# A change to a kernel

A Trainium2 kernel in raw Bass. Each change is traced through the code before it is run; then its result is given, and at the end why.

## The inputs

From the reference program:

~~~python
D_MODEL = 2048
BATCH = 1
SEQ = 256
DEPTH = 1
MIX_WIDTH = D_MODEL
POOL_WIDTH = MIX_WIDTH // 2
POOL_WINDOWS = (2, 4, 8, 16)
POOL_GROUP = POOL_WIDTH // len(POOL_WINDOWS)
ATTN_WIDTH = MIX_WIDTH - POOL_WIDTH
HEAD_DIM = 128
N_HEADS = ATTN_WIDTH // HEAD_DIM
DILATED_PATTERNS = ((128, 1), (512, 4), (2048, 16))
MAX_WINDOW = max(w for w, _ in DILATED_PATTERNS)
Q_BLOCK = 128
IN_WIDTH = POOL_WIDTH + 3 * ATTN_WIDTH
D_FF = 4 * D_MODEL
NORM_EPS = 1e-6
N_BRANCH = 4
BRANCH_WIDTH = 512
EPS = 1e-6
N_MOD = 6
DA_HEADS = 4
DA_QK_DIM = 64
DA_V_DIM = 128
N_BUCKETS = 32
MAX_DISTANCE = 128
ML_HEADS = 4
ML_DIM = 128
ML_CONV = 4
GLA_HEADS = 4
GLA_DK = 64
GLA_DV = 128
GLA_RANK = 16
GLA_TAU = 16.0
CHUNK = 64
S5_CH = 16
S5_GROUPS = BRANCH_WIDTH // S5_CH
S5_STATE = 64
FFN_HIDDEN = -(-(8 * D_MODEL) // (3 * 256)) * 256
DA_QK_W = DA_HEADS * 2 * DA_QK_DIM
DA_V_W = DA_HEADS * DA_V_DIM
ML_W = ML_HEADS * ML_DIM
GLA_K_W = GLA_HEADS * GLA_DK
GLA_V_W = GLA_HEADS * GLA_DV
def setup_inputs(seed=0):
    out = dict(first_inputs(seed))
    for name, value in second_inputs(seed + 1).items():
        if name != "x":
            out[name + "_2"] = value
    return out
def setup_inputs(seed=0):
    import zlib
    import numpy as np
    out = dict(_drawn_inputs(seed))
    spreads = {}
    factors = {'ada_b_2': 3.315,
     'norm_g_2': 7.569,
     'gla_ba_2': 6.012,
     's5_a_re_2': 64.0,
     's5_a_im_2': 64.0,
     's5_log_dt_2': 64.0,
     's5_b_re_2': 64.0,
     's5_b_im_2': 64.0,
     's5_c_re_2': 64.0,
     's5_c_im_2': 64.0,
     's5_glu_b_2': 64.0,
     'b_gate_2': 36.443,
     'rel_bias_2': 7.784}
    for name, (base, spread) in spreads.items():
        noise = np.random.default_rng([zlib.crc32(name.encode()), seed]).standard_normal(out[name].shape)
        drawn = base * np.exp(spread * noise) if base else spread * noise
        out[name] = __import__('jax').numpy.asarray(drawn.astype(out[name].dtype))
    for name, factor in factors.items():
        out[name] = (out[name] * factor).astype(out[name].dtype)
    return out
~~~

## The kernel

This version passes the check below. Parts that the changes do not touch are left out, as marked.

~~~python
from contextlib import ExitStack
import numpy as np
import concourse.bass as bass
from concourse import mybir
F32 = mybir.dt.float32
F32R = mybir.dt.float32r
ALU = mybir.AluOpType
ACT = mybir.ActivationFunctionType
AX_X = mybir.AxisListType.X
P = 128
S = 256
D = 2048
KT = D // P
TT = S // P
EPS = 1e-6
NEG = -1e30
UK = 2
COLS = 512
FT = COLS // P
RAW = 4
LEAD = 4
UA = KT // UK
UB = FT // UK
D_FF = 4 * D
FFN = 5632
MLP_SUPER = D_FF // COLS
FFN_SUPER = FFN // COLS
R_IN, R_OUT, R_MLP, R_IN2, R_GATE, R_OUT2, R_FFN = 0, 8, 12, 44, 56, 76, 80
H_IN, H_OUT, H_MLP, H_IN2, H_GATE, H_OUT2, H_FFN = 0, 4, 6, 46, 52, 68, 70
# ... lines 30 to 42 left out
BR_HEADS = 4
# ... lines 44 to 62 left out
ADA_COLS = 768
ADA_F = ADA_COLS // P
ADA_GROUPS = 6 * D // ADA_COLS
ADA_RING = 4
ADA_ACC, ADA_SLOTS = 56, 59
G_IN, G_OUT, G_MLP, G_IN2, G_GATE, G_OUT2 = 0, 2, 4, 12, 13, 15
# ... lines 69 to 74 left out
CW = P + S
# ... lines 76 to 97 left out
X_PIECES = ((0, 2), (2, 4), (4, 8), (8, 16))
# ... lines 99 to 111 left out
def shape_constants():
# ... lines 113 to 136 left out
    exact = N_BUCKETS // 2
    large = exact + (np.log(np.maximum(n, 1) / exact) / np.log(MAX_DISTANCE / exact) * (N_BUCKETS - exact)).astype(int)
    bucket = np.where(n < exact, n, np.minimum(large, N_BUCKETS - 1))
    for i in range(384):
        if n[i] >= 0:
            c["rowsel"][64 + bucket[i], i] = 1.0
        else:
            c["rowsel"][64 + N_BUCKETS, i] = NEG
# ... lines 145 to 151 stand in the diff
hn_var hn_std m_conv m_silu m_absz m_log m_rows m_bc m_BT m_qk m_vT_psum m_vT m_A m_E m_S m_ST_psum m_ST m_out_psum
m_out m_sig g_z_psum g_z g_absz g_log g_arg g_exp g_qk g_att_psum g_att_read g_vT_psum g_vT g_att g_x_copied
g_out_psum g_out g_sig s_dt s_trig s_sin s_pow s_table s_pad s_turned s_BT s_bu_psum s_bu s_x s_cpad s_cturned s_CT
s_y_psum s_y s_z s_glu_psum s_glu x_normed x_parked x_back op_hi sig_free merged_hi merged_ready res_ready stored
act_chain dve_chain pool_chain scratch_out rows_ready inverse_ready cleared""".split()
def two_blocks(nc, a, consts, columns, x_by_dim, s5_in, out):
    ctx = ExitStack()
    def sb(name, shape, dt=F32):
        return ctx.enter_context(nc.sbuf_tensor(name, shape, dt))
    sem = {n: ctx.enter_context(nc.semaphore(n)) for n in SEMS}
# ... lines 162 to 164 left out
    drained = [sem["drained0"], sem["drained1"]]
# ... lines 166 to 168 left out
    hop_hi = sb("hop_hi_part", [P, KT, S], F32R)
    hop_lo = sb("hop_lo_part", [P, KT, S], F32R)
# ... lines 171 to 173 left out
    w_hi = sb("w_hi", [P, LEAD, UK, COLS], F32R)
    w_lo = sb("w_lo", [P, LEAD, UK, COLS], F32R)
# ... lines 176 to 180 left out
    mod = sb("mod", [P, 6 * KT])
    gains = sb("gains", [P, P])
    gain5, gain6, gain7, gain8 = (gains[:, i * KT:(i + 1) * KT] for i in range(1, 5))
    gain_rows = arena[:, 71, 0:P]
    sums = sb("token_sums", [P, 6, TT, 4])
    tok_var, tok_guess, tok_inv = (sb(n, [P, 6 * TT]) for n in ("tok_var", "tok_guess", "tok_inv"))
# ... lines 187 to 205 left out
    PS = [ctx.enter_context(nc.psum_tensor(f"ps{i}", [P, 512], F32)) for i in range(8)]
    SETS = [(PS[0], PS[1]), (PS[2], PS[3])]
    def C(name, rows=P, lo=0, n=None):
        at, w = CONST[name]
        return const[0:rows, at + lo:at + (w if n is None else lo + n)]
    def vec(name, i=0, n=1):
        g, r, k = VEC[name]
        return vecs[:, g * P + r + i:g * P + r + i + n]
    def T(t, n=None):
        return arena[:, t, :] if n is None else arena[:, t:t + n, :]
    def flat(ap):
        return ap.rearrange("p a b -> p (a b)")
    ident = C("ident")
# ... lines 219 to 227 left out
    def span(t, off, n):
        return arena[:, :, :].rearrange("p a b -> p (a b)")[:, t * S + off:t * S + off + n]
    x_tok = flat(x[:, :, :]).rearrange("p (t d) -> p t d", t=TT)
    def tok(t, n):
        return span(t, 0, TT * n).rearrange("p (t d) -> p t d", t=TT)
    def part(c):
        return slice(c * COLS, (c + 1) * COLS)
    HID_TOK, SILU_TOK, PROD_TOK = tok(0, COLS), tok(16, COLS), tok(20, COLS)
    Y_TOK, SCALED_TOK = tok(32, D), tok(0, D)
# ... lines 237 to 242 stand in the diff
    def units(w):
        return w.rearrange("(q k p) n -> q p k n", p=P, k=UK)
    w_in, w_out, w_up, w_down = (units(a[n][0]) for n in ("w_in", "w_out", "w_up", "w_down"))
    w_in2, w_out2, w_ffn_in, w_ffn_out = (units(a[n][0]) for n in ("w_in_2", "w_out_2", "ffn_w_in_2", "ffn_w_out_2"))
    w_gate = a["w_gate_2"][0].rearrange("i (q k p) n -> i q p k n", p=P, k=UK)
    w_branch = a["w_branch_2"][0].rearrange("i (q k p) n -> i q p k n", p=P, k=UK)
    ada_w = a["ada_w_2"][0].rearrange("(k p) n -> k p n", p=P)
# ... lines 250 to 252 left out
    HOP = {0: 0, 1: 16, 2: 24, 3: 32, 5: 48, 7: 64}
    TURNED = {3: 0, 5: 4, 7: 8}
# ... lines 255 to 257 left out
    def _(sp):
        def load_x(i):
            k0, k1 = X_PIECES[i]
            sp.dma_start(T(XT + k0, k1 - k0), x_by_dim[:, k0:k1]).then_inc(x_in[i], 16)
        def load_tokens(c):
            sp.dma_start(x_tok[:, :, part(c)],
                         a["x"][0][:, part(c)].rearrange("(t p) d -> p t d", p=P)).then_inc(sem["tokens_in"], 16)
        def load(R, j, src, cond=True):
            if cond:
                sp.wait_ge(sem["lo_ready"], R * 8 + (j - RAW + 1))
            sp.dma_start(w_raw[:, j % RAW], src).then_inc(raw_landed[j % RAW], 16)
        def ada(slots, j, g, col):
            for i, u in enumerate(slots):
                if u + ADA_AHEAD == j:
# ... lines 272 to 275 left out
                    sp.dma_start(span(ADA_SLOTS, (k % ADA_RING) * ADA_COLS, ADA_COLS),
                                 ada_w[k, :, col(i // KT)]).then_inc(ada_landed[k % ADA_RING], 16)
# ... lines 278 to 302 left out
        with sp.Fori(0, MLP_SUPER // 2 - 1) as i:
            ada_col = sp.snap(i * ADA_COLS + G_MLP * ADA_COLS)
            cols = [sp.snap(i * (2 * COLS) + (1 + par) * COLS) for par in range(2)]
            rows = [sp.snap(i * (2 * UB) + k) for k in range(2 * UB)]
# ... lines 307 to 323 left out
        for c in range(12):
            for q in range(UA):
                ada(ADA_ONE, UA * c + q, G_IN2, ada_cols(G_IN2))
                if c == 3:
                    sp.wait_ge(sem["lo_ready"], (R_IN2 + 3) * 8 + q - RAW + 1)
# ... lines 329 to 333 left out
                else:
                    col = c * COLS if c < 3 else (c - 1) * COLS if c < 8 else COL_GLA + (c - 8) * COLS
                    col = COL_S5 if c == 11 else col
# ... lines 337 to 347 left out
        for q in range(2 * UA):
            col = 0 if q < UA else FFN
            load(R_FFN, q, w_ffn_in[q % UA, :, :, col:col + COLS])
        with sp.Fori(0, FFN_SUPER - 1) as c:
            ca = sp.snap(c * COLS + COLS)
            cg = sp.snap(c * COLS + (FFN + COLS))
            rows = [sp.snap(c * UB + k) for k in range(UB)]
# ... lines 355 to 363 left out
        for c in range(4):
            for t in range(TT):
                sp.wait_ge(sem["res_ready"], 4 + TT * c + t + 1)
                sp.dma_start(out[0, t * P:(t + 1) * P, part(c)], LAST_TOK[:, t, part(c)]).then_inc(sem["stored"], 16)
        sp.wait_ge(sem["stored"], 16 * 8)
    @block.tensor
    def _(pe):
        def mm(o, w, r, start=True, stop=True):
            return nc.tensor.matmul(o, w, r, start=start, stop=stop, skip_group_check=True)
        def unit(R, j, s, hi, lo, k0, first, last, ftiles=FT):
            pe.wait_ge(sem["lo_ready"], R * 8 + (j + 1))
            slot = j % LEAD
# ... lines 376 to 382 left out
            m.then_inc(sem["unit_done"], 1)
        def early_unit(j, s, last):
# ... lines 385 to 387 left out
            slot = j % LEAD
# ... lines 389 to 393 left out
            pe.wait_ge(sem["lo_ready"], R_IN * 8 + (j + 1))
            for f in range(FT):
                o, cols = place(f)
                for k in range(UK):
                    m = mm(o, w_lo[:, slot, k, cols], hop_hi[:, UK * j + k], start=False, stop=last and k == UK - 1)
            m.then_inc(sem["unit_done"], 1)
        def token_unit(R, j, s, hi, lo, k0, first, last):
            pe.wait_ge(sem["lo_ready"], R * 8 + (j + 1))
            slot = j % LEAD
            for k in range(UK):
                for t in range(TT):
                    o, rows = SETS[s][t][:], slice(t * P, (t + 1) * P)
                    mm(o, hi[:, k0 + k, rows], w_hi[:, slot, k, :], start=first and k == 0, stop=False)
# ... lines 407 to 412 stand in the diff
                if ready:
                    ready(q)
                unit(R, j0 + q, s, hi, lo, UK * q, q == 0, q == nu - 1, ftiles)
                if between:
                    between(j0 + q)
        def token_chunk(R, j0, H, s, hi=hop_hi, lo=hop_lo, nu=UA, ready=None, between=None):
            pe.wait_ge(drained[s], H + 1)
            for q in range(nu):
                if ready:
                    ready(q)
                token_unit(R, j0 + q, s, hi, lo, UK * q, q == 0, q == nu - 1)
                if between:
                    between(j0 + q)
# ... lines 426 to 432 left out
        def normed(n):
            return lambda q: pe.wait_ge(sem["hop_ready"], (HOP[1] if n == 2 else HOP[n]) + UK * (q + 1))
        def turn_chunk(n, c, src, banks):
            for f in range(FT):
                for t in range(TT):
                    m = nc.tensor.transpose(PS[banks[f // 2]][:, ((f % 2) * TT + t) * P:((f % 2) * TT + t + 1) * P],
                                            src[:, t, c * COLS + f * P:c * COLS + (f + 1) * P], ident)
            m.then_inc(sem["x_turned"], 1)
# ... lines 441 to 461 left out
        def modulation(used):
            pe.wait_ge(sem["ada_used"], used)
            for f in range(ADA_F):
                m = mm(PS[7][:, f:f + 1], span(ADA_ACC, f * P, P), ones[:, 0:1])
            m.then_inc(sem["mod_psum"], 1)
        def stored(p):
            pe.wait_ge(drained[p % 2], H_IN + p // 2 + 2)
# ... lines 469 to 483 left out
                m.then_inc(sem["inv_psum"], 1)
# ... lines 485 to 518 left out
                        pe.wait_ge(sem["mod_ready"], G_IN + 1)
# ... lines 520 to 528 left out
                pe.wait_ge(sem["mod_ready"], G_IN + 2)
# ... lines 530 to 540 left out
        def last_heads(u):
# ... lines 542 to 557 left out
            for c in range(3):
                if u == OUT_LAST[c] + 2:
                    pe.wait_ge(drained[c % 2], H_OUT + c // 2 + 2)
# ... lines 561 to 563 left out
                    else:
                        pe.wait_ge(sem["xT_ready"], TURNED[3] + c)
# ... lines 566 to 571 left out
        for j, (c, q) in enumerate(OUT_ORDER):
            if q == 0:
                pe.wait_ge(drained[c % 2], H_OUT + c // 2 + 1)
# ... lines 575 to 578 left out
        def down(R, j0, H, s0, par, ready, between=None):
            pe.wait_ge(sem["hid_ready"], ready)
# ... lines 581 to 583 left out
        def last_rows(q):
            if q == 3:
                pe.wait_ge(drained[1], H_MLP + 1)
                pe.wait_ge(sem["xT_ready"], TURNED[3] + 3)
# ... lines 588 to 594 left out
        token_chunk(R_MLP, 0, H_MLP, 0, ready=last_rows)
        with pe.Fori(0, MLP_SUPER // 2 - 1) as i:
            R, H = R_MLP + 1 + 4 * i, H_MLP + 5 * i
# ... lines 598 to 601 left out
            down(R, 8, H + 1, 0, 0, 2 * i + 1, between=turn_at(11, 2 * i + 1))
            token_chunk(R, 16, H + 3, 0)
            down(R, 24, H + 3, 1, 1, 2 * i + 2, between=group_sum)
        R, H = R_MLP + 29, H_MLP + 35
        token_chunk(R, 0, H, 1, between=turn_at(3, MLP_SUPER - 2))
        down(R, 8, H + 1, 0, 0, MLP_SUPER - 1, between=turn_at(11, MLP_SUPER - 1))
        def last_group(u):
            if u == 21:
                modulation((G_MLP + MLP_SUPER // 2) * KT)
        down(R, 16, H + 3, 0, 1, MLP_SUPER, between=last_group)
        def turn_scaled(n, c):
            banks = ((4, 5), (6, 7))[c % 2]
# ... lines 614 to 620 stand in the diff
                    turn_scaled(n, q // 2 + 1)
                normed(n)(q)
            return steps
        pe.wait_ge(sem["hid_ready"], MLP_SUPER)
        pe.wait_ge(sem["mod_ready"], G_IN2)
        turn_scaled(5, 0)
        def turn_gain(bank):
            nc.tensor.transpose(PS[bank][:, 0:P], gains[:], ident).then_inc(sem["gain_turned"], 1)
        def gain_steps(u):
            if u == 12:
                pe.wait_ge(sem["gain_ready"], 1)
                pe.wait_ge(sem["xT_ready"], TURNED[5] + 4)
                turn_gain(4)
        for c in range(4):
            chunk(R_IN2, UA * c, H_IN2 + c // 2, c % 2, ftiles=1 if c == 3 else FT, ready=scaled_rows(5) if c == 0 else None,
                  between=gain_steps)
        modulation((G_IN2 + 1) * KT)
        def attention_steps(h):
            def steps(u):
                q = u % UA
                if q == 0:
                    for c in range(2):
                        pe.wait_ge(drained[c], H_IN2 + 3 - c)
                    if h >= 1:
                        pe.wait_ge(sem["d_masked"], 2 * h)
                    else:
                        pe.wait_ge(sem["gain_rows"], 1)
# ... lines 648 to 659 left out
                if q == 5:
                    if h == 0:
                        pe.wait_ge(sem["mod_ready"], G_IN2 + 1)
# ... lines 663 to 720 left out
        def gla_steps(u):
# ... lines 722 to 727 left out
            if u % 4 == 2 and u // 4 < GLA_STEPS:
# ... lines 729 to 734 left out
                q0, k0 = (28, 30) if level == 0 else (44, 46)
                for h in range(BR_HEADS):
                    rows = slice(64 * (h % 2), 64 * (h % 2) + 64)
# ... lines 738 to 797 left out
        def last_steps(u):
# ... lines 799 to 807 left out
            for g in range(2):
                if u == ADA_GATE[KT * g + KT - 1] + 2:
                    modulation((G_GATE + g + 1) * KT)
        for i in range(4):
            R, H = R_GATE + 5 * i, H_GATE + 4 * i
            steps = (gla_steps, lambda u: s5_steps(u // 20, u % 20), lambda u: s5_steps(2 + u // 20, u % 20), last_steps)[i]
            for n in range(4):
                chunk(R, 10 * n, H + n, 0, between=steps)
                if n == 0:
                    pe.wait_ge(sem["hid_ready"], i + (MLP_SUPER + 1))
                chunk(R, 10 * n + UA, H + n, 1, hid_hi[:, 0], hid_lo[:, 0], UB, between=steps)
        def mix_sums(u):
            if u == 26:
# ... lines 821 to 838 stand in the diff
                    turn_hidden(PROD_TOK, m + base, drained[1], H + 2)
            return steps
        def ffn_step(R, H, at, par, m):
            token_chunk(R, at, H, 0, between=product_turn(at + 3, m, H - 1))
            token_chunk(R, at + UA, H, 1)
            down(R, at + 16, H + 1, 0, par, m + (base + 1))
        PAIRS = FFN_SUPER // 2 - 1
        with pe.Fori(0, PAIRS) as i:
            for par in range(2):
                ffn_step(R_FFN + 2 + 6 * i, H_FFN + 1 + 6 * i + 3 * par, 24 * par, par, 2 * i + par)
        R, H = R_FFN + 2 + 6 * PAIRS, H_FFN + 1 + 6 * PAIRS
# ... lines 850 to 855 left out
    def _(act):
        def copy(o, i, scale=1.0):
            return nc.scalar.activation(o, i, ACT.Copy, scale=scale)
        def split(R, j, first=False, cols=COLS):
            act.wait_ge(raw_landed[j % RAW], (R * (8 // RAW) + j // RAW) * 16 + 16)
            if not first:
                act.wait_ge(sem["unit_done"], R * 8 + (j - LEAD + 1))
            copy(w_hi[:, j % LEAD, :, 0:cols], w_raw[:, j % RAW, :, 0:cols]).then_inc(sem["hi_ready"], 1)
        def halves(ap):
            return ap.rearrange("p (a b) -> p a b", a=2)
        def store_chunk(s, tile):
            for b in range(2):
                m = copy(arena[:, tile(2 * b), :], halves(SETS[s][b][:]))
            m.then_inc(drained[s], 1)
        def squares(n, g, src):
            nc.scalar.activation(T(NORM_SQ[n] + 4 * g, 4), T(src + 4 * g, 4), ACT.Square).then_inc(sem["sq_ready"], 1)
        def token_square(i, c, src, spare):
            for t in range(TT):
                m = nc.scalar.activation(span(spare, t * COLS, COLS), src[:, t, part(c)], ACT.Square, accum_out=sums[:, i, t, c:c + 1])
            return m
        def token_guess(k, i, n=1):
            act.wait_ge(sem["tok_var"], k)
            cols = slice(TT * i, TT * (i + n))
            inverse_root(tok_guess[:, cols], tok_var[:, cols]).then_inc(sem["tok_guess"], 1)
        def evict_turned(n, c, banks, scale, bias=None):
            act.wait_ge(sem["x_turned"], TURNED[n] + c + 1)
# ... lines 882 to 888 left out
            m.then_inc(sem["xT_ready"], 1)
        chained = [0]
        def then(ins):
            chained[0] += 1
            ins.then_inc(sem["act_chain"], 1)
            act.wait_ge(sem["act_chain"], chained[0])
        def inverse_root(o, v):
            return nc.scalar.activation(o, v, ACT.Abs_reciprocal_sqrt)
        def norm(n):
            guess(n)
            for k in range(NORM_TILES[n]):
                act.wait_ge(sem["normed"], NORMED[n] + k + 1)
                copy(hop_hi[:, NORM_DST[n] + k], T(NORM_T[n] + k)).then_inc(sem["hop_hi"], 1)
        def hi_pair(n, b):
            act.wait_ge(sem["xT_ready"], TURNED[n] + b // 2 + 1)
            copy(hop_hi[:, 2 * b:2 * b + 2], T(XT + 2 * b, 2)).then_inc(sem["hop_hi"], 2)
        def turned_rows(n, c, scale, bias):
            evict_turned(n, c, ((4, 5), (6, 7))[c % 2], scale, bias)
            hi_pair(n, 2 * c)
            hi_pair(n, 2 * c + 1)
        def guess(n):
            act.wait_ge(sem["var_ready"], n)
            inverse_root(std[:], var[:]).then_inc(sem["std_ready"], 1)
# ... lines 912 to 920 left out
            m.then_inc(sem["hop_hi"], 2)
            if b < LEAD:
                split(0, b, first=True)
        def first_mixer(u):
# ... lines 925 to 931 left out
                    m.then_inc(sem["tok_sums"], 1)
# ... lines 933 to 942 left out
            for h in range(HEADS):
# ... lines 944 to 946 left out
                if u == SCORES_AT[h] + 1:
                    act.wait_ge(sem["a_negmax"], h + 1)
                    e = span(46, CW * (h % 2), CW)
                    for qt, cols in enumerate((slice(0, P), slice(P, CW))):
                        m = nc.scalar.activation(e[:, cols], e[:, cols], ACT.Exp, scale=A_SCALE,
                                                 bias=st[:, h % 2, 2 + qt:3 + qt])
# ... lines 953 to 961 left out
            for i, first in enumerate((0, 2)):
                if u == (57, 59)[i]:
                    for g, bank in zip(POOL_ORDER[first:first + 2], ((4, 5), (6, 7))[i]):
                        act.wait_ge(sem["pool_psum"], POOL_ORDER.index(g) + 1)
                        for f in range(2):
                            m = nc.scalar.activation(T(2 * g + f), PS[bank][:, f * S:(f + 1) * S], ACT.Copy,
                                                     scale=vec("pool_scale", 2 * g + f))
# ... lines 969 to 1002 left out
                act.wait_ge(sem["unit_done"], R_OUT * 8 + 3 * UA + b + 1)
# ... lines 1004 to 1021 left out
                token_square(SUM_MLP, 3, x_tok, 40).then_inc(sem["tok_sums"], 1)
# ... lines 1023 to 1042 left out
            act.wait_ge(sem["rows_ready"], c + 1)
# ... lines 1044 to 1054 left out
        both_squares(3).then_inc(sem["tok_sums"], 1)
# ... lines 1056 to 1075 left out
                    copy(gain_rows[32:32 + KT, :], PS[4][32:32 + KT, 0:P]).then_inc(sem["gain_rows"], 1)
# ... lines 1077 to 1092 left out
        rows = BR_HEADS
        for h in range(BR_HEADS):
            c = 4 + h
            for q in range(UA):
# ... lines 1097 to 1100 left out
                if q in (1, 2):
# ... lines 1102 to 1104 left out
                    for qt, cols in enumerate((slice(0, P), slice(P, CW))):
                        i = nc.scalar.activation(e[:, cols], e[:, cols], ACT.Exp, bias=st[:, 0, 2 * m + qt:2 * m + qt + 1],
                                                 accum_out=st[:, 1, 2 * m + qt:2 * m + qt + 1])
# ... lines 1108 to 1209 left out
        def last_steps(u):
# ... lines 1211 to 1213 left out
            if u == 2:
                act.wait_ge(sem["s_glu_psum"], 1)
                for f in range(4):
                    m = nc.scalar.activation(T(28 + f), PS[4 + f // 2][:, (f % 2) * S:(f % 2 + 1) * S], ACT.Sigmoid,
                                             bias=vec("s5_glu_b_2", f))
                m.then_inc(sem["s_glu"], 1)
        for i in range(4):
            source = (0, 4, 0, 24)[i]
            for j in range(40):
                split(R_GATE + 5 * i, j + LEAD)
                if j == (4 if i == 3 else 0):
# ... lines 1225 to 1227 left out
                    copy(hid_hi[:, 0], T(source, FT)).then_inc(sem["op_hi"], 1)
                if j % 10 == 7:
# ... lines 1230 to 1233 left out
                    else:
# ... lines 1235 to 1237 left out
                            act.wait_ge(sem["sig_free"], 4 * (i - 1) + n)
                        o = T(4, FT)
                    for f in range(FT):
                        m = nc.scalar.activation(o[:, f], SETS[0][f // 2][:, (f % 2) * S:(f % 2 + 1) * S],
                                                 ACT.Sigmoid, bias=vec("b_gate_2", i * KT + FT * n + f))
                    m.then_inc(drained[0], 1)
                (gla_steps, lambda u: s5_steps(u // 20, u % 20), lambda u: s5_steps(2 + u // 20, u % 20), last_steps)[i](j)
                if i == 3 and j >= 37:
# ... lines 1246 to 1276 stand in the diff
                act.wait_ge(sem["gain_turned"], 2)
                copy(gain_rows[64:64 + KT, :], PS[4][64:64 + KT, 0:P]).then_inc(sem["gain_rows"], 1)
        PAIRS = FFN_SUPER // 2 - 1
        with act.Fori(0, PAIRS) as i:
            for j in range(48):
                split(R_FFN + 2 + 6 * i, j + LEAD)
                if j % 24 == 4:
# ... lines 1284 to 1286 left out
        R, m = R_FFN + 2 + 6 * PAIRS, 2 * PAIRS + MLP_SUPER
        for j in range(48):
            split(R, j + LEAD)
            if j % 24 == 4:
                hidden_hi(j // 24, m + j // 24)
            if j % 24 == 7:
                silu()
            if j == 44:
                hidden_hi(0, m + 2)
        for j in range(UA - LEAD):
            split(R + 6, j + LEAD)
        for c in range(4):
# ... lines 1299 to 1305 stand in the diff
        steps = [0]
        def then(ins):
            steps[0] += 1
            ins.then_inc(sem["dve_chain"], 1)
            dve.wait_ge(sem["dve_chain"], steps[0])
        def stt(o, i0, scalar, i1, op0, op1, **k):
            return V.scalar_tensor_tensor(o, i0, scalar, i1, op0, op1, **k)
        def split(R, j, cols=COLS):
            dve.wait_ge(sem["hi_ready"], R * 8 + (j + 1))
            V.tensor_tensor(w_lo[:, j % LEAD, :, 0:cols], w_raw[:, j % RAW, :, 0:cols],
                            w_hi[:, j % LEAD, :, 0:cols].bitcast(F32), ALU.subtract).then_inc(sem["lo_ready"], 1)
        def halves(ap):
            return ap.rearrange("p (a b) -> p a b", a=2)
        def add_tokens(R, j, s, at, c):
            dve.wait_ge(sem["unit_done"], R * 8 + (j + 1))
            for t in range(TT):
                m = V.tensor_tensor(at[:, t, part(c)], SETS[s][t][:], at[:, t, part(c)], ALU.add)
            m.then_inc(drained[s], 1)
        def newton(o, v, guess):
            then(stt(v, v, -0.5, guess, ALU.mult, ALU.mult))
            then(V.tensor_tensor(v, v, guess, ALU.mult))
            return stt(o, v, 1.5, guess, ALU.add, ALU.mult)
        def token_variance(k, i, sig, count):
            dve.wait_ge(sig, count)
            v = tok_var[:, TT * i:TT * (i + 1)]
            then(V.reduce_sum(v, sums[:, i], axis=AX_X))
            V.tensor_scalar(v, v, 1.0 / D, EPS, ALU.mult, ALU.add).then_inc(sem["tok_var"], 1)
        def token_inverse(k, i, n=1):
            cols = slice(TT * i, TT * (i + n))
            dve.wait_ge(sem["tok_guess"], k)
            then(newton(tok_inv[:, cols], tok_var[:, cols], tok_guess[:, cols]))
        def norm(n, src, gain, midway=None):
            dve.wait_ge(sem["sum_ready"], n)
            V.tensor_scalar(var[:], NORM_BANK, 1.0 / (NORM_TILES[n] * P), EPS, ALU.mult, ALU.add).then_inc(sem["var_ready"], 1)
            dve.wait_ge(sem["std_ready"], n)
            then(newton(rstd[:], var[:], std[:]))
            tiles, dst, lag = NORM_TILES[n], NORM_DST[n], 1
            for i in range(tiles + lag):
                if midway is not None and i == 4:
                    midway()
                if i < tiles:
                    stt(T(NORM_T[n] + i), src(i), gain(i), rstd[:], ALU.mult, ALU.mult).then_inc(sem["normed"], 1)
                k = i - lag
                if k >= 0:
                    dve.wait_ge(sem["hop_hi"], HOP[n] + k + 1)
                    V.tensor_tensor(hop_lo[:, dst + k], T(NORM_T[n] + k), hop_hi[:, dst + k].bitcast(F32),
                                    ALU.subtract).then_inc(sem["hop_ready"], 1)
        def lo_pair(n, b):
            dve.wait_ge(sem["hop_hi"], HOP[n] + 2 * (b + 1))
            V.tensor_tensor(hop_lo[:, 2 * b:2 * b + 2], T(XT + 2 * b, 2), hop_hi[:, 2 * b:2 * b + 2].bitcast(F32),
                            ALU.subtract).then_inc(sem["hop_ready"], 2)
        def scale_rows(dst, src, i):
            for c in range(4):
                for t in range(TT):
                    m = V.tensor_scalar(dst[:, t, part(c)], src[:, t, part(c)], inverse(i, t), None, ALU.mult)
                m.then_inc(sem["rows_ready"], 1)
# ... lines 1362 to 1369 left out
        dve.sem_inc(drained[0], 1)
# ... lines 1371 to 1375 left out
            dve.wait_ge(sem["hop_hi"], 2 * (b + 1))
            for k in range(2 * b, 2 * b + 2):
                m = stt(hop_lo[:, k], T(XT + k), vec("norm_mix_g", k), hop_hi[:, k].bitcast(F32), ALU.mult, ALU.subtract)
            m.then_inc(sem["hop_ready"], 2)
# ... lines 1380 to 1394 left out
        def ada(slots, j, g):
            for i, u in enumerate(slots):
                if u == j:
                    k = i % KT
                    slot = k % ADA_RING
# ... lines 1400 to 1408 left out
        def modulation(g):
            dve.wait_ge(sem["mod_psum"], g + 1)
            vg, r, _ = VEC["ada_b_2"]
            cols = bass.ds(g * ADA_F, ADA_F)
            V.tensor_tensor(mod[:, cols], PS[7][:, 0:ADA_F], vecs[:, bass.ds(g * ADA_F + (vg * P + r), ADA_F)],
                            ALU.add).then_inc(sem["mod_ready"], 1)
        def first_mixer(u):
            for h in range(HEADS):
# ... lines 1417 to 1428 left out
                if u == SCORES_AT[h] + 2:
                    dve.wait_ge(sem["a_exp"], h + 1)
                    for qt, cols in enumerate(QT):
                        m = stt(s[:, cols], s[:, cols], 1.0, C("count")[:, cols], ALU.mult, ALU.mult,
                                accum_out=stat[:, 4 + qt:5 + qt])
# ... lines 1434 to 1439 left out
            dve.wait_ge(sem["unit_done"], R_IN * 8 + UA * (p + 1))
# ... lines 1441 to 1447 left out
                token_variance(1, SUM_X, sem["tok_sums"], 1)
# ... lines 1449 to 1457 left out
                dve.wait_ge(sem["inv_psum"], 1)
# ... lines 1459 to 1502 left out
                token_variance(2, SUM_MLP, sem["tok_sums"], 2)
# ... lines 1504 to 1506 left out
        with dve.Fori(0, MLP_SUPER // 2 - 1) as i:
            R, H = R_MLP + 1 + 4 * i, H_MLP + 5 * i
# ... lines 1509 to 1517 left out
        dve.wait_ge(sem["mod_ready"], G_MLP + MLP_SUPER // 2 - 1)
        then(stt(gain5, mod[:, KT:2 * KT], 1.0, vec("norm_g_2", 0, KT), ALU.add, ALU.mult))
        V.tensor_tensor(gain6, mod[:, 2 * KT:3 * KT], vec("norm_g_2", KT, KT), ALU.mult).then_inc(sem["gain_ready"], 1)
        dve.wait_ge(sem["gain_ready"], 1)
        dve.wait_ge(sem["wide_in"], 16)
# ... lines 1523 to 1536 left out
                m.then_inc(sem["rows_ready"], 1)
        mid, both = (tok_var[:, TT * i:TT * (i + 1)] for i in (SUM_MID, SUM_Y))
        dve.wait_ge(sem["tok_sums"], 3)
# ... lines 1540 to 1543 left out
        stt(both, mid, EPS, both, ALU.mult, ALU.add).then_inc(sem["tok_var"], 1)
# ... lines 1545 to 1578 left out
        def s5_inputs():
            wide = [P, 16, S5_CH]
# ... lines 1581 to 1653 left out
        rows = BR_HEADS
# ... lines 1655 to 1688 left out
        def mlstm_scores(h):
# ... lines 1690 to 1692 left out
            for qt, cols in enumerate(QT):
                m = stt(e[:, cols], PS[5][:, cols], ML_SCALE, e[:, cols], ALU.mult, ALU.mult,
                        accum_out=st[:, 1, 4 + qt:5 + qt])
# ... lines 1696 to 1823 left out
        def s5_output(t):
            dve.wait_ge(sem["s_y_psum"], t + 1)
            stt(T(40 + t), T(40 + t), vec("s5_d_2", t), PS[6][:, 0:S], ALU.mult, ALU.add).then_inc(sem["s_y"], 1)
# ... lines 1827 to 1836 left out
        for i in range(4):
            R, H = R_GATE + 5 * i, H_GATE + 4 * i
            source = (0, 4, 0, 24)[i]
            for j in range(40):
                split(R, j + LEAD)
                if j == (5 if i == 3 else 1):
                    dve.wait_ge(sem["op_hi"], i + 1)
                    V.tensor_tensor(hid_lo[:, 0], T(source, FT), hid_hi[:, 0].bitcast(F32),
                                    ALU.subtract).then_inc(sem["hid_ready"], 1)
                if j % 10 == 9:
                    n = j // 10
                    sig = T(4, FT) if i else merged(n)
                    dve.wait_ge(drained[0], H + (n + 2))
                    dve.wait_ge(sem["unit_done"], R * 8 + (j + 1))
                    for b in range(2):
                        m = V.tensor_tensor(sig[:, 2 * b:2 * b + 2], halves(SETS[1][b][:]), sig[:, 2 * b:2 * b + 2], ALU.mult)
                    m.then_inc(drained[1], 1)
                    dve.wait_ge(drained[1], H + (n + 2))
                    if i:
                        V.tensor_tensor(merged(n), merged(n), sig, ALU.add).then_inc(sem["sig_free"], 1)
                        if i < 3:
                            dve.wait_ge(sem["sig_free"], 4 * (i - 1) + n + 1)
                (gla_steps, lambda u: s5_steps(u // 20, u % 20), lambda u: s5_steps(2 + u // 20, u % 20), last_steps)[i](j)
                if i == 3 and j >= 38:
                    for n in ((0, 1), (2, 3))[j - 38]:
# ... lines 1862 to 1899 stand in the diff
                m = V.tensor_tensor(PROD_TOK[:, t], SETS[1][t][:], SILU_TOK[:, t], ALU.mult)
            m.then_inc(drained[1], 1)
        for j in range(2 * UA):
            split(R_FFN, j + LEAD)
            if j < 2:
                lo_pair(7, 2 * j + 4)
                lo_pair(7, 2 * j + 5)
        dve.wait_ge(sem["cleared"], 2)
        dve.wait_ge(sem["unit_done"], R_FFN * 8 + 2 * UA)
        product(H_FFN)
        PAIRS = FFN_SUPER // 2 - 1
        with dve.Fori(0, PAIRS) as i:
            R, H = R_FFN + 2 + 6 * i, H_FFN + 1 + 6 * i
            for j in range(48):
# ... lines 1914 to 1917 left out
                if j % 24 == 15:
                    dve.wait_ge(sem["unit_done"], R * 8 + (j + 1))
# ... lines 1920 to 1922 left out
        for j in range(48):
# ... lines 1924 to 1927 left out
            if j % 24 == 15:
                dve.wait_ge(sem["unit_done"], R * 8 + (j + 1))
# ... lines 1930 to 1934 left out
        dve.wait_ge(sem["wide_in"], 48)
        for j in range(UA):
            if j < UA - LEAD:
                split(R, j + LEAD)
            down_ends(R, j, 0, 0, ACC_TOK)
            if j % UB == UB - 1:
                n = j // UB
                dve.wait_ge(drained[n % 2], R_END_H - 2 + n // 2 + 2)
# ... lines 1943 to 1950 stand in the diff
                    ALU.mult, ALU.add).then_inc(sem["res_ready"], 1)
    @block.gpsimd
    def _(pool):
        G = nc.gpsimd
        steps = [0]
        def then(ins):
            steps[0] += 1
            ins.then_inc(sem["pool_chain"], 1)
            pool.wait_ge(sem["pool_chain"], steps[0])
# ... lines 1960 to 1962 left out
        pool.wait_ge(sem["lo_ready"], 12)
# ... lines 1964 to 1983 left out
        for g in POOL_ORDER:
            w = POOL_WINDOWS[g]
            p = IN_ORDER.index(g // 2)
            pool.wait_ge(drained[p % 2], H_IN + p // 2 + 2)
# ... lines 1988 to 1997 left out
            scale = C("poolfix", lo=g * pad, n=pad).unsqueeze(1).to_broadcast([P, 2, pad])
# ... lines 1999 to 2005 left out
        pool.dma_start(wide, a["norm_final_g"].partition_broadcast(P)).then_inc(sem["wide_in"], 16)
        pool.wait_ge(sem["hop_ready"], HOP[7])
# ... lines 2008 to 2010 left out
        bias = span(28, 0, BR_HEADS * CW).rearrange("p (h j) -> p h j", h=BR_HEADS)
        pool.dma_start(bias[:, :, 0:P], bass.AP(tensor, P - 1 + P, at + [[1, P]])).then_inc(sem["bias_in"], 16)
        pool.dma_start(bias[:, :, P:CW], bass.AP(tensor, P - 1, at + [[1, S]])).then_inc(sem["bias_in"], 16)
        def gain_out(i):
            pool.wait_ge(sem["gain_rows"], i + 1)
# ... lines 2016 to 2019 left out
        pool.wait_ge(sem["mod_ready"], G_IN2 + 1)
# ... lines 2021 to 2084 left out
        pool.dma_start(wide, gain_scratch[0].partition_broadcast(P)).then_inc(sem["wide_in"], 16)
        pool.wait_ge(sem["res_ready"], 4)
        G.memset(T(0, KT), 0.0).then_inc(sem["cleared"], 1)
        gain_out(1)
        pool.dma_start(wide, gain_scratch[1].partition_broadcast(P)).then_inc(sem["wide_in"], 16)
# ... lines 2090 to 2114 left out
~~~

## The check

Each version is built for the chip and then run in the instruction-level simulator with its race detector on. The run must end, and the outputs must be finite and agree with the reference within bounds. A version can fail by a data race, a semaphore race, a deadlock, NaN or inf, wrong values, a read of memory that it has not written, or a refusal by the build. The simulator fills memory that was never written with NaN and refuses most reads of bytes that still belong to an earlier tile.

## Change 1, to the kernel above

~~~diff
--- before.py
+++ after.py
@@ -145,7 +145,7 @@
     return np.concatenate([c[n] for n in CONST], axis=1)
 SEMS = """const_in gain_turned gain_ready vec_in tokens_in small_in x_turned cs_ready lam_sums lam_exps
 bias_rows_ready bias_psum bias_copied bias_in hi_ready lo_ready unit_done drained0 drained1 sq_ready sum_ready
-var_ready std_ready normed hop_hi hop_ready tok_sums tok_var tok_guess inv_psum xT_ready gain_rows wide_in mix_read
+var_ready std_ready normed hop_hi hop_ready tok_sums tok_var tok_guess half_done inv_psum xT_ready gain_rows wide_in mix_read
 pool_w_in pooled pool_psum pool_ready a_scores a_masked a_negmax a_exp a_probs a_probsT_psum a_probsT a_vT_psum a_vT
 a_out_psum a_out hid_sq hid_turned hid_hi hid_ready ada_used mod_psum mod_ready small_w_in gates_ready d_scores
 d_masked d_negmax d_exp d_probs d_probsT_psum d_probsT d_vT_psum d_vT d_out_psum d_out branch_ready hn_sq hn_sum
@@ -237,6 +237,11 @@
     MIX_TOK, ACC_TOK, LAST_TOK = tok(0, D), tok(0, D), tok(32, D)
     wide = span(48, 0, D)
     XT = 16
+    HALF_D = D // 2
+    def half(h):
+        return slice(h * HALF_D, (h + 1) * HALF_D)
+    STAGGER = LEAD
+    MIX_COL, NEXT_COL = (8, 1), (0, 9)
     SUM_X, SUM_MLP, SUM_MID, SUM_Y, SUM_MIX, SUM_FFN = range(6)
     def inverse(i, t):
         return tok_inv[:, TT * i + t:TT * i + t + 1]
@@ -407,6 +412,13 @@
                     mm(o, hi[:, k0 + k, rows], w_lo[:, slot, k, :], start=False, stop=False)
                     m = mm(o, lo[:, k0 + k, rows], w_hi[:, slot, k, :], start=False, stop=last and k == UK - 1)
             m.then_inc(sem["unit_done"], 1)
+        def token_half(j, s, t, hi, lo, k0, first, last):
+            slot, o, rows = j % LEAD, SETS[s][t][:], slice(t * P, (t + 1) * P)
+            for k in range(UK):
+                mm(o, hi[:, k0 + k, rows], w_hi[:, slot, k, :], start=first and k == 0, stop=False)
+                mm(o, hi[:, k0 + k, rows], w_lo[:, slot, k, :], start=False, stop=False)
+                m = mm(o, lo[:, k0 + k, rows], w_hi[:, slot, k, :], start=False, stop=last and k == UK - 1)
+            return m
         def chunk(R, j0, H, s, hi=hop_hi, lo=hop_lo, nu=UA, ftiles=FT, ready=None, between=None):
             pe.wait_ge(drained[s], H + 1)
             for q in range(nu):
@@ -614,7 +626,7 @@
             pe.wait_ge(sem["rows_ready"], TURNED[n] + c + 1)
             if c >= 2:
                 pe.wait_ge(sem["xT_ready"], TURNED[n] + c - 1)
-            turn_chunk(n, c, Y_TOK if n == 7 else SCALED_TOK, banks)
+            turn_chunk(n, c, SCALED_TOK, banks)
         def scaled_rows(n):
             def steps(q):
                 if q in (0, 2, 4):
@@ -821,18 +833,57 @@
                 modulation((G_OUT2 + 1) * KT)
         def merged_split(q):
             pe.wait_ge(sem["merged_ready"], q // 2 + 1)
-        for c in range(4):
+        for c in range(3):
             token_chunk(R_OUT2, UA * c, H_OUT2 + c // 2, c % 2, ready=merged_split if c == 0 else None, between=mix_sums)
+        pe.wait_ge(drained[1], H_OUT2 + 2)
+        for q in range(UA - STAGGER):
+            token_unit(R_OUT2, 3 * UA + q, 1, hop_hi, hop_lo, UK * q, q == 0, False)
+            mix_sums(3 * UA + q)
+        for q in range(UA - STAGGER, UA):
+            pe.wait_ge(sem["lo_ready"], R_OUT2 * 8 + (3 * UA + q + 1))
+            m = token_half(3 * UA + q, 1, 0, hop_hi, hop_lo, UK * q, False, q == UA - 1)
+        m.then_inc(sem["half_done"], 1)
+        for q in range(UA - STAGGER, UA):
+            m = token_half(3 * UA + q, 1, 1, hop_hi, hop_lo, UK * q, False, q == UA - 1)
+            m.then_inc(sem["unit_done"], 1)
         pe.wait_ge(sem["mod_ready"], ADA_GROUPS)
-        turn_scaled(7, 0)
+        def turn_half(t):
+            pe.wait_ge(sem["rows_ready"], TURNED[7] + t + 1)
+            for b in range(STAGGER):
+                if t == 1:
+                    pe.wait_ge(sem["xT_ready"], TURNED[7] + b + 1)
+                for k in range(2 * b, 2 * b + 2):
+                    m = nc.tensor.transpose(PS[4 + b][:, (k % 2) * P:(k % 2 + 1) * P],
+                                            Y_TOK[:, t, k * P:(k + 1) * P], ident)
+                m.then_inc(sem["x_turned"], 1)
+        def turn_rest(c):
+            pe.wait_ge(sem["rows_ready"], TURNED[7] + c + 1)
+            pe.wait_ge(sem["xT_ready"], TURNED[7] + STAGGER + 2 * (c - 1))
+            turn_chunk(7, c, Y_TOK, ((4, 5), (6, 7))[c % 2])
+        turn_half(0)
         base = MLP_SUPER + 4
         def gain_last(u):
             if u == 12:
                 pe.wait_ge(sem["gain_ready"], 2)
-                pe.wait_ge(sem["xT_ready"], TURNED[7] + 4)
+                pe.wait_ge(sem["xT_ready"], TURNED[7] + 2 * STAGGER + 2)
                 turn_gain(4)
-        for s in range(2):
-            token_chunk(R_FFN, UA * s, H_FFN, s, ready=scaled_rows(7) if s == 0 else None, between=gain_last)
+        pe.wait_ge(drained[0], H_FFN + 1)
+        for t in range(TT):
+            for q in range(STAGGER):
+                if t == 0:
+                    pe.wait_ge(sem["lo_ready"], R_FFN * 8 + (q + 1))
+                    if q == 3:
+                        turn_half(1)
+                elif q in (1, 3):
+                    turn_rest(2 + q // 2)
+                pe.wait_ge(sem["hop_ready"], HOP[7] + STAGGER * t + q + 1)
+                m = token_half(q, 0, t, hop_hi, hop_lo, UK * q, q == 0, False)
+                if t == 1:
+                    m.then_inc(sem["unit_done"], 1)
+        for q in range(STAGGER, UA):
+            pe.wait_ge(sem["hop_ready"], HOP[7] + UK * (q + 1))
+            token_unit(R_FFN, q, 0, hop_hi, hop_lo, UK * q, False, q == UA - 1)
+        token_chunk(R_FFN, UA, H_FFN, 1, between=gain_last)
         def product_turn(at, m, H):
             def steps(u):
                 if u == at:
@@ -1246,31 +1297,73 @@
                     for n in ((0, 1), (2,), (3,))[j - 37]:
                         act.wait_ge(sem["sig_free"], 8 + n + 1)
                         copy(hop_hi[:, FT * n:FT * n + FT], merged(n)).then_inc(sem["merged_hi"], 1)
-        for j in range(4 * UA):
+        def mix_square(c, t, junk):
+            return nc.scalar.activation(junk, SETS[c % 2][t][:], ACT.Square, accum_out=sums[:, SUM_MIX, t, c:c + 1])
+        def row_square(t, h, spare):
+            return nc.scalar.activation(span(spare, 0, HALF_D), x_tok[:, t, half(h)], ACT.Square, accum_out=sums[:, SUM_X, t, h:h + 1])
+        def row_guess(k, col, n=1):
+            act.wait_ge(sem["tok_var"], k)
+            inverse_root(tok_guess[:, col:col + n], tok_var[:, col:col + n]).then_inc(sem["tok_guess"], 1)
+        def ffn_pair(t, b):
+            act.wait_ge(sem["x_turned"], TURNED[7] + STAGGER * t + b + 1)
+            cols = slice(t * P, (t + 1) * P)
+            for k in range(2 * b, 2 * b + 2):
+                m = nc.scalar.activation(T(XT + k)[:, cols], PS[4 + b][:, (k % 2) * P:(k % 2 + 1) * P],
+                                         ACT.Identity, scale=gain7[:, k:k + 1], bias=mod[:, 3 * KT + k:3 * KT + k + 1])
+            m.then_inc(sem["xT_ready"], 1)
+            act.wait_ge(sem["xT_ready"], TURNED[7] + STAGGER * t + b + 1)
+            copy(hop_hi[:, 2 * b:2 * b + 2, cols], T(XT + 2 * b, 2)[:, :, cols]).then_inc(sem["hop_hi"], 1)
+        def ffn_rows(c):
+            act.wait_ge(sem["x_turned"], TURNED[7] + 2 * STAGGER + c - 1)
+            for f in range(FT):
+                k = FT * c + f
+                m = nc.scalar.activation(T(XT + k), PS[((4, 5), (6, 7))[c % 2][f // 2]][:, (f % 2) * S:(f % 2 + 1) * S],
+                                         ACT.Identity, scale=gain7[:, k:k + 1], bias=mod[:, 3 * KT + k:3 * KT + k + 1])
+            m.then_inc(sem["xT_ready"], 1)
+            act.wait_ge(sem["xT_ready"], TURNED[7] + 2 * STAGGER + c - 1)
+            for b in (2 * c, 2 * c + 1):
+                copy(hop_hi[:, 2 * b:2 * b + 2], T(XT + 2 * b, 2)).then_inc(sem["hop_hi"], 2)
+        for j in range(4 * UA - LEAD):
             split(R_OUT2, j + LEAD)
             if j % UA == UA - 1:
                 c = j // UA
                 for t in range(TT):
-                    m = nc.scalar.activation(span(24, t * COLS, COLS), SETS[c % 2][t][:], ACT.Square, accum_out=sums[:, SUM_MIX, t, c:c + 1])
+                    m = mix_square(c, t, span(24, t * COLS, COLS))
                 m.then_inc(sem["mix_read"], 1)
-        token_guess(4, SUM_MIX)
-        for c in range(4):
-            act.wait_ge(sem["res_ready"], c + 1)
-            m = token_square(SUM_X, c, x_tok, 16 + 4 * c)
+        act.wait_ge(sem["half_done"], 1)
+        mix_square(3, 0, span(67, 0, COLS)).then_inc(sem["mix_read"], 1)
+        row_guess(4, MIX_COL[0])
+        for h in range(2):
+            act.wait_ge(sem["res_ready"], h + 1)
+            m = row_square(0, h, 59 + 4 * h)
         m.then_inc(sem["tok_sums"], 1)
-        token_guess(5, SUM_X)
-        def ffn_rows(c):
-            turned_rows(7, c, lambda k: gain7[:, k:k + 1], lambda k: mod[:, 3 * KT + k:3 * KT + k + 1])
-        ffn_rows(0)
-        ffn_rows(1)
+        act.wait_ge(sem["unit_done"], R_FFN * 8)
+        mix_square(3, 1, span(69, 0, COLS)).then_inc(sem["mix_read"], 1)
+        row_guess(5, NEXT_COL[0], 2)
+        split(R_FFN, 0)
+        ffn_pair(0, 0)
+        split(R_FFN, 1)
+        ffn_pair(0, 1)
+        act.wait_ge(sem["res_ready"], 3)
+        row_square(1, 0, 24)
+        ffn_pair(0, 2)
+        act.wait_ge(sem["res_ready"], 4)
+        row_square(1, 1, 28).then_inc(sem["tok_sums"], 1)
+        ffn_pair(0, 3)
+        row_guess(6, NEXT_COL[1])
+        split(R_FFN, 2)
+        split(R_FFN, 3)
+        for b in range(STAGGER):
+            ffn_pair(1, b)
+        ffn_rows(2)
         def silu():
             for t in range(TT):
                 m = nc.scalar.activation(SILU_TOK[:, t], SETS[0][t][:], ACT.Silu)
             m.then_inc(drained[0], 1)
         for j in range(2 * UA):
             split(R_FFN, j + LEAD)
-            if j < 2:
-                ffn_rows(j + 2)
+            if j == 0:
+                ffn_rows(3)
             if j == 7:
                 silu()
             if j == 14:
@@ -1299,7 +1392,7 @@
             act.wait_ge(drained[c % 2], R_END_H - 2 + c // 2 + 2)
             m = token_square(SUM_FFN, c, ACC_TOK, (24, 28, 56, 60)[c])
         m.then_inc(sem["tok_sums"], 1)
-        token_guess(6, SUM_FFN)
+        token_guess(7, SUM_FFN)
     @block.vector
     def _(dve):
         V = nc.vector
@@ -1862,38 +1955,78 @@
                         dve.wait_ge(sem["merged_hi"], n + 1)
                         V.tensor_tensor(hop_lo[:, FT * n:FT * n + FT], merged(n), hop_hi[:, FT * n:FT * n + FT].bitcast(F32),
                                         ALU.subtract).then_inc(sem["merged_ready"], 1)
-        for j in range(4 * UA):
+        def gained_mix(c, t):
+            return V.tensor_tensor(MIX_TOK[:, t, part(c)], SETS[c % 2][t][:], wide[:, part(c)], ALU.mult)
+        def row_variance(col, i, t, n):
+            v = tok_var[:, col:col + 1]
+            then(V.reduce_sum(v, sums[:, i, t, 0:n], axis=AX_X))
+            return V.tensor_scalar(v, v, 1.0 / D, EPS, ALU.mult, ALU.add)
+        def row_inverse(k, col, n=1):
+            dve.wait_ge(sem["tok_guess"], k)
+            cols = slice(col, col + n)
+            then(newton(tok_inv[:, cols], tok_var[:, cols], tok_guess[:, cols]))
+        def add_mix(t, h):
+            col = MIX_COL[t]
+            stt(x_tok[:, t, half(h)], MIX_TOK[:, t, half(h)], tok_inv[:, col:col + 1], x_tok[:, t, half(h)],
+                ALU.mult, ALU.add).then_inc(sem["res_ready"], 1)
+        def scaled(t, cols):
+            col = NEXT_COL[t]
+            return V.tensor_scalar(Y_TOK[:, t, cols], x_tok[:, t, cols], tok_inv[:, col:col + 1], None, ALU.mult)
+        def lo_half(t, b):
+            cols = slice(t * P, (t + 1) * P)
+            dve.wait_ge(sem["hop_hi"], HOP[7] + STAGGER * t + b + 1)
+            V.tensor_tensor(hop_lo[:, 2 * b:2 * b + 2, cols], T(XT + 2 * b, 2)[:, :, cols],
+                            hop_hi[:, 2 * b:2 * b + 2, cols].bitcast(F32), ALU.subtract).then_inc(sem["hop_ready"], 1)
+        for j in range(4 * UA - LEAD):
             split(R_OUT2, j + LEAD)
             ada(ADA_ONE, j, G_OUT2)
             if j == 20:
                 dve.wait_ge(sem["mod_ready"], G_OUT2)
                 then(stt(gain7, mod[:, 4 * KT:5 * KT], 1.0, vec("norm_g_2", 2 * KT, KT), ALU.add, ALU.mult))
-            if j == 28:
-                modulation(G_OUT2)
-            if j == 30:
-                dve.wait_ge(sem["mod_ready"], ADA_GROUPS)
-                V.tensor_tensor(gain8, mod[:, 5 * KT:6 * KT], vec("norm_g_2", 3 * KT, KT), ALU.mult).then_inc(sem["gain_ready"], 1)
             if j % UA == UA - 1:
                 c = j // UA
                 dve.wait_ge(sem["wide_in"], 32)
                 dve.wait_ge(sem["mix_read"], c + 1)
                 for t in range(TT):
-                    m = V.tensor_tensor(MIX_TOK[:, t, part(c)], SETS[c % 2][t][:], wide[:, part(c)], ALU.mult)
+                    m = gained_mix(c, t)
                 m.then_inc(drained[c % 2], 1)
-        token_variance(4, SUM_MIX, sem["mix_read"], 4)
-        token_inverse(4, SUM_MIX)
+        modulation(G_OUT2)
+        dve.wait_ge(sem["mod_ready"], ADA_GROUPS)
+        V.tensor_tensor(gain8, mod[:, 5 * KT:6 * KT], vec("norm_g_2", 3 * KT, KT), ALU.mult).then_inc(sem["gain_ready"], 1)
         dve.wait_ge(sem["x_back"], 16)
-        for c in range(4):
-            dve.wait_ge(drained[c % 2], H_OUT2 + c // 2 + 2)
-            for t in range(TT):
-                m = stt(x_tok[:, t, part(c)], MIX_TOK[:, t, part(c)], inverse(SUM_MIX, t), x_tok[:, t, part(c)],
-                        ALU.mult, ALU.add)
-            m.then_inc(sem["res_ready"], 1)
-        token_variance(5, SUM_X, sem["tok_sums"], 4)
-        token_inverse(5, SUM_X)
-        scale_rows(Y_TOK, x_tok, SUM_X)
-        for b in range(4):
-            lo_pair(7, b)
+        dve.wait_ge(sem["mix_read"], 4)
+        row_variance(MIX_COL[0], SUM_MIX, 0, 4).then_inc(sem["tok_var"], 1)
+        then(gained_mix(3, 0))
+        row_inverse(4, MIX_COL[0])
+        add_mix(0, 0)
+        add_mix(0, 1)
+        dve.wait_ge(sem["mix_read"], 5)
+        then(row_variance(MIX_COL[1], SUM_MIX, 1, 4))
+        dve.wait_ge(sem["tok_sums"], 4)
+        row_variance(NEXT_COL[0], SUM_X, 0, 2).then_inc(sem["tok_var"], 1)
+        gained_mix(3, 1).then_inc(drained[1], 1)
+        row_inverse(5, NEXT_COL[0], 2)
+        scaled(0, half(0)).then_inc(sem["rows_ready"], 1)
+        split(R_FFN, 0)
+        dve.wait_ge(drained[1], H_OUT2 + 3)
+        add_mix(1, 0)
+        lo_half(0, 0)
+        add_mix(1, 1)
+        lo_half(0, 1)
+        split(R_FFN, 1)
+        lo_half(0, 2)
+        lo_half(0, 3)
+        dve.wait_ge(sem["tok_sums"], 5)
+        row_variance(NEXT_COL[1], SUM_X, 1, 2).then_inc(sem["tok_var"], 1)
+        row_inverse(6, NEXT_COL[1])
+        scaled(1, half(0)).then_inc(sem["rows_ready"], 1)
+        split(R_FFN, 2)
+        for c in (2, 3):
+            scaled(0, part(c))
+            scaled(1, part(c)).then_inc(sem["rows_ready"], 1)
+        split(R_FFN, 3)
+        for b in range(STAGGER):
+            lo_half(1, b)
         def product(H):
             dve.wait_ge(drained[0], H + 2)
             for t in range(TT):
@@ -1943,8 +2076,8 @@
                 for t in range(TT):
                     m = V.tensor_tensor(LAST_TOK[:, t, part(n)], ACC_TOK[:, t, part(n)], wide[:, part(n)], ALU.mult)
         then(m)
-        token_variance(6, SUM_FFN, sem["tok_sums"], 5)
-        token_inverse(6, SUM_FFN)
+        token_variance(7, SUM_FFN, sem["tok_sums"], 6)
+        token_inverse(7, SUM_FFN)
         for c in range(4):
             for t in range(TT):
                 stt(LAST_TOK[:, t, part(c)], LAST_TOK[:, t, part(c)], inverse(SUM_FFN, t), x_tok[:, t, part(c)],
~~~

### Trace

1. Hunks in order.
- SEMS gains `half_done`.
- New constants: `HALF_D`=1024, `STAGGER`=4, `MIX_COL`=(8,1), `NEXT_COL`=(0,9).
- PE: `token_half` added; `turn_scaled` always uses `SCALED_TOK`.
- PE: chunk 3 of `R_OUT2` and chunk 0 of `R_FFN` are split by token tile; `turn_half` uses PS[4..7].
- ACT: per-tile squares and guesses, `ffn_pair`, `ffn_rows`; junk goes to tiles 67-70, 59-66, 24-31; the final guess count becomes 7.
- DVE: per-tile variance, `add_mix`, `scaled`, `lo_half`; the final counts become 7 and 6.

2. Constants. UA=8, LEAD=RAW=4, R_OUT2=76, R_FFN=80, H_OUT2=68, TURNED[7]=8, HOP[7]=64. The `R_OUT2` loops now split j+4=4..31, absolute units 612..639. `split(R_FFN,0..3)` supply 640..643, so the split count is unchanged. ACT `split(R_FFN,0)` waits `unit_done` ≥ 637, and `split(R_FFN,3)` waits ≥ 640. PE raises 637..640 only in the t=1 halves of units 28..31, the last readers of slots 0..3. The weight slots are safe. The FFN units 0..3 likewise increment only at t==1.

3. Semaphore counts.
- `x_turned`/`xT_ready`: `turn_half(0)` gives 9..12, `turn_half(1)` 13..16, `turn_rest(2)` 17, `turn_rest(3)` 18. `ffn_rows(c)` waits 8+8+c-1 = 17, 18. `gain_last` waits 18.
- `turn_rest(2)` waits `xT_ready` 8+4+2=14, which means banks 4 and 5 were read by `ffn_pair(1,0..1)`. `turn_rest(3)` waits 16, covering banks 6 and 7. `turn_half(1)` waits 9..12 bank by bank.
- `hop_hi`: eight single increments give 65..72, and `ffn_rows` adds 74..80. The unchanged `lo_pair(7,4..7)` waits 74..80. `hop_ready` mirrors this, and PE waits 74 at q=4.
- `rows_ready`: 9, 10, 11, 12. `turn_rest(2)` waits 11 and `turn_rest(3)` waits 12.
- `tok_var`/`tok_guess` run 4, 5, 6, 7; `tok_sums` 4, 5, 6; `mix_read` 1..5; `res_ready` 1..4. All agree with their waits.

4. Deadlock? PE at FFN t=0: q=0 needs `lo_ready` 641 and `hop_ready` 65. DVE reaches these via `split(R_FFN,0)` and `lo_half(0,0)`; ACT supplies them first. ACT's `res_ready` 3 and 4 come from `add_mix(1,0)` and `add_mix(1,1)`, which need only `ffn_pair(0,0)`. q=2 needs `lo_ready` 643, from DVE `split(R_FFN,2)`, which needs ACT `split(R_FFN,2)` after `row_guess(6)`. That needs `tok_sums` 5 and `lo_half(0,3)`, which depend only on `turn_half(0)`. At q=3 PE waits 644, which DVE gives after `rows_ready` 12, and then runs `turn_half(1)`. At t=1, q=3, `turn_rest(3)` needs `ffn_pair(1,3)`, which depends on `turn_half(1)` alone. ACT `split(R_FFN,4)` needs `unit_done` 641, given at t=1, q=0. The chain has no cycle.

5. PSUM around `half_done`. SETS[1] is (PS[2], PS[3]). ACT squares PS[2] while PE writes PS[3], a different bank. DVE `gained_mix(3,0)` follows `mix_read` 4, and `gained_mix(3,1)` follows `mix_read` 5, so ACT and DVE never share a bank at once. `start` falls on q==0 separately for PS[0] and PS[1], so each bank has one accumulation group. PE transposes into PS[7] after `mod_ready` ≥ ADA_GROUPS. `drained[1]` reaches 71 from `gained_mix(3,1)`, issued after the completed `then(gained_mix(3,0))`, and `token_chunk(R_FFN, UA, H_FFN, 1)` waits for 71.

6. `hop_hi` overwritten while PE still reads it? `ffn_pair(0,0)` follows `act.wait_ge(unit_done, R_FFN*8)`, so all `R_OUT2` matmuls are complete. `lo_half` inherits this through `hop_hi`. The t=1 pairs write columns 128..255 while PE reads columns 0..127 for t=0.

7. Columns of `tok_var`. Columns 8 and 1 belong to SUM_MIX here, 0 and 9 to SUM_X. Guess 5 covers columns 0..1: column 1 is finished by `then(row_variance(...))` and column 0 carries the increment. `add_mix(1,·)` reads `tok_inv` column 1 and `scaled(0,·)` reads column 0, both after `row_inverse(5,0,2)`. Column 9 follows `row_inverse(6)`. `sums[:, SUM_X, t, 0:2]` holds two halves of 1024, which sum to the full row of D. The values agree with the old code.

8. Same-engine reads on DVE. The Trainium skill, "VectorE: DVE Perf Modes", warns that a same-engine read after a write needs a semaphore.
- `add_mix(0,0)` reads `MIX_TOK[:,0,0:1024]`, written by chunks 0 and 1 in the loop, and `add_mix(0,1)` reads chunk 2. The old `dve.wait_ge(drained[c % 2], ...)` waits are removed, so another line must order them. The later `then(...)` calls wait on later DVE instructions, and `mix_read` 4 descends from PE's wait on `drained[1]` ≥ 70 and `drained[0]` ≥ 70, covering chunks 0 and 1. Chunk 2 raises `drained[0]` to 71, which DVE does not wait on directly. It rests on the `mod_ready` self-wait and the `dve_chain` waits on later instructions of the in-order DVE queue.
- `scaled(1, half(0))` reads `x_tok` written by `add_mix(1,0)`; `tok_sums` 5 descends from `res_ready` 3 and 4.
- `scaled(0, part(2))` follows `tok_sums` 4, which descends from `res_ready` 2.

9. Junk outputs on ACT.
- `span(67,0,512)` covers tiles 67-68 and `span(69,...)` covers 69-70, both below `gain_rows` at tile 71.
- `row_square(0,h)` writes tiles 59-62 and 63-66. These overlap the ada ring: `ADA_SLOTS`=59, 4×768 floats = 12 tiles, 59..70. The last ada slots are read by DVE in `ada(ADA_ONE, j, G_OUT2)`.
- Is that read ordered before ACT's write to 67-68? ACT waits `half_done`. PE issues that after `mix_sums(26)`, which calls `modulation`, which waits `ada_used` ≥ (G_OUT2+1)·KT. So every slot has landed and been consumed. u=26 is q=2, inside `range(UA - STAGGER)`, so the call still happens. `ADA_ONE` is not printed, but its last entry must precede u=26 on PE.
- `row_square(1,0,24)` writes tiles 24-27, and `row_square(1,1,28)` writes 28-31. These are XT tiles k=8..15, which `ffn_rows(2)` and `ffn_rows(3)` overwrite later. Is that write-after-write ordered? `ffn_rows(2)` waits `x_turned` 17, which descends from `rows_ready` 11, then `tok_sums` 5, carried by the second square. The first square has no increment of its own. It is covered by `ffn_pair(0,2)`'s self-wait on `xT_ready`, on a later instruction of the FIFO ACT queue.
- Tiles 24-27 also held the loop's junk from `mix_square`. Those writes precede `mix_read` 3, which DVE waited on before `res_ready` 3.

10. `Y_TOK` (tiles 32-47) is written by `scaled` after `tok_guess` 5, which follows `unit_done` 640. The location of `merged` is not printed; its readers finished before `merged_ready` 4, which PE awaited. Pool's memset of `T(0,KT)` waits `res_ready` 4. The last reader of `MIX_TOK` is `add_mix(1,1)`, which carries that fourth increment. All new operands are SBUF or PSUM on ACT and DVE, with at most one PSUM input each.

11. Weighing. Counts match, no wait cycle appears, and banks stay exclusive. The riskiest new access is the ACT junk written into the ada ring at tiles 59-70, which `pe.wait_ge(sem["ada_used"], used)` closes ahead of `half_done`. Next is the chunk-2 read of `MIX_TOK`, which rests on DVE's later self-waits. The forecast is a pass.

Verdict before the run: it passes the check (chance of passing: 77 in 100).

### Result

The version passed the check.

## Why change 1 passed

A near version failed with a data race:

~~~text
PsumBankConflict: PSUM bank conflict (core 0): Activation READ(ps4) and the earlier PE WRITE(ps4) both use PSUM bank 4, partitions 0-31, and nothing orders them: the earlier instruction is PE instruction #12103 and engine Activation is only synchronized with PE instructions through #12101.
Prior Instruction I-12454 :  PE Matmult out=[dt.float32@ps4_set+384:[[512, 128], [1, 128]]] in=[dt.float32@const_set:[[2536, 128], [1, 128]], dt.float32@arena_set+8576:[[18432, 128], [1, 128]]] start_tensor_calc=True stop_tensor_calc=True is_transpose=True tile_size=(128, 128) tile_position=(0, 0)  update:S[x_turned]++1
[cut]
~~~

From that version to this one:

~~~diff
--- before.py
+++ after.py
@@ -851,11 +851,13 @@
             pe.wait_ge(sem["rows_ready"], TURNED[7] + t + 1)
             for b in range(STAGGER):
+                if t == 1:
+                    pe.wait_ge(sem["xT_ready"], TURNED[7] + b + 1)
                 for k in range(2 * b, 2 * b + 2):
-                    m = nc.tensor.transpose(PS[4 + 2 * t + b // 2][:, (k % 4) * P:(k % 4 + 1) * P],
+                    m = nc.tensor.transpose(PS[4 + b][:, (k % 2) * P:(k % 2 + 1) * P],
                                             Y_TOK[:, t, k * P:(k + 1) * P], ident)
                 m.then_inc(sem["x_turned"], 1)
         def turn_rest(c):
             pe.wait_ge(sem["rows_ready"], TURNED[7] + c + 1)
-            pe.wait_ge(sem["xT_ready"], TURNED[7] + STAGGER * (c - 1))
+            pe.wait_ge(sem["xT_ready"], TURNED[7] + STAGGER + 2 * (c - 1))
             turn_chunk(7, c, Y_TOK, ((4, 5), (6, 7))[c % 2])
         turn_half(0)
@@ -1307,5 +1309,5 @@
             cols = slice(t * P, (t + 1) * P)
             for k in range(2 * b, 2 * b + 2):
-                m = nc.scalar.activation(T(XT + k)[:, cols], PS[4 + 2 * t + b // 2][:, (k % 4) * P:(k % 4 + 1) * P],
+                m = nc.scalar.activation(T(XT + k)[:, cols], PS[4 + b][:, (k % 2) * P:(k % 2 + 1) * P],
                                          ACT.Identity, scale=gain7[:, k:k + 1], bias=mod[:, 3 * KT + k:3 * KT + k + 1])
             m.then_inc(sem["xT_ready"], 1)
~~~

The weakest place is the hand-over from `turn_half` to `ffn_pair`: ACT evicts pair b while PE already transposes pair b+1. The Trainium skill, "PSUM — Partial Sum Buffer", states the rule: two engines must not use the same bank and quadrant at once, even at different columns.

The near version wrote `PS[4 + 2 * t + b // 2]`, so pairs 0 and 1 shared bank 4. The message names I-12454, a transpose to `ps4_set+384` from `arena_set+8576`. That is 32·256 + 3·128, so `Y_TOK` t=0, k=3, the end of pair 1. The ACT read is `ffn_pair(0, 0)`: #12101 stands two PE instructions before #12103, so it is the k=1 transpose, and `ffn_pair(0, 1)` already waits for the k=3 one. It waits for `x_turned` 9, raised at the end of pair 0, which fits "synchronized … through #12101". On a chip the skill gives a collision error and wrong reads (not run).

This version writes `PS[4 + b]`, one bank per pair, and `ffn_pair` reads the same bank. Both token tiles now reuse banks 4 to 7, so two waits guard the reuse. `pe.wait_ge(sem["xT_ready"], TURNED[7] + b + 1)` holds t=1 until 9..12, bank by bank. `turn_rest` waits for 14 before rewriting banks 4 and 5, and for 16 before banks 6 and 7.

The trace in hindsight. Step 3 came closest: its `xT_ready` counts (9..12, 14, 16) close the bank reuse. No step stated that `PS[4 + b]` keeps ACT's read of pair b off PE's write of pair b+1, and step 11 named the ada ring as riskiest instead.

Step 4 is false twice. "need only `ffn_pair(0,0)`": `add_mix(1,0)` precedes `lo_half(0,0)` and follows waits on `hi_ready` 641 and `drained[1]` 71. "depend only on `turn_half(0)`": `lo_half(0,3)` also follows DVE `split(R_FFN, 1)`, which waits for `hi_ready` 642. Neither wait forms a cycle.

Steps 9 (`ADA_ONE`) and 10 (`merged`) rested on left-out lines. The pass settles those, and step 8's chunk-2 `MIX_TOK` read, for the simulator only.

To carry over. When PE transposes are signalled in small groups and another engine evicts each group while PE writes the next, check that consecutive groups land in different PSUM banks, since disjoint columns are not enough. Check too that each rewrite of a bank waits for the count that marks its last eviction.
